# Reordered matmuls in the GLA state increments, and rescheduled last-head statistics at the start of the convolution phase

A Trainium2 kernel in raw Bass, reviewed for correctness before it was run.

## The reference

~~~python
import jax, jax.numpy as jnp
from jax import lax
import numpy as np
D_MODEL = 1024
BATCH = 1
SEQ = 4096
DEPTH = 1
CHUNK = 64
PLE_DIM = 256
GLA_HEADS = 4
GLA_DK = 64
GLA_DV = 128
GLA_WIDTH = GLA_HEADS * GLA_DV
GLA_QK = GLA_HEADS * GLA_DK
GATE_RANK = 16
GATE_TAU = 16.0
CONV_WIDTH = 512
CONV_K = 3
D_MIX = GLA_WIDTH + CONV_WIDTH
SPLITS = [GLA_QK, GLA_QK, GLA_WIDTH, GLA_WIDTH, GATE_RANK,
          CONV_WIDTH, CONV_WIDTH, CONV_WIDTH, CONV_WIDTH]
D_IN = int(sum(SPLITS))
EPS = 1e-6
kernel_name = "hybrid_gla_shortconv_block"
def _rmsnorm(x, w):
    xf = x.astype(jnp.float32)
    y = xf * lax.rsqrt(jnp.mean(xf * xf, axis=-1, keepdims=True) + EPS)
    return (y * w.astype(jnp.float32)).astype(x.dtype)
def _gla_chunked(q, k, v, log_a):
    b, s, h, dk = q.shape
    dv = v.shape[-1]
    nc = s // CHUNK
    qc = q.reshape(b, nc, CHUNK, h, dk).astype(jnp.float32)
    kc = k.reshape(b, nc, CHUNK, h, dk).astype(jnp.float32)
    vc = v.reshape(b, nc, CHUNK, h, dv).astype(jnp.float32)
    cum = jnp.cumsum(log_a.reshape(b, nc, CHUNK, h, dk).astype(jnp.float32), axis=2)
    cum_end = cum[:, :, -1:]
    k_dec = kc * jnp.exp(cum_end - cum)
    gamma = jnp.exp(cum_end[:, :, 0])
    d_state = jnp.einsum('bnchk,bnchv->bnhkv', k_dec, vc)
    def step(state, inp):
        g, ds = inp
        state = g[..., None] * state + ds
        return state, state
    init = jnp.zeros((b, h, dk, dv), jnp.float32)
    _, states = lax.scan(step, init, (jnp.moveaxis(gamma, 1, 0), jnp.moveaxis(d_state, 1, 0)))
    states = jnp.moveaxis(states, 0, 1)
    o = jnp.einsum('bnchk,bnhkv->bnchv', qc, states)
    return o.reshape(b, s, h, dv).astype(q.dtype)
def _causal_depthwise_conv(u, w, bias):
    up = jnp.pad(u, ((0, 0), (CONV_K - 1, 0), (0, 0)))
    s = u.shape[1]
    out = bias
    for j in range(CONV_K):
        out = out + w[j] * up[:, j:j + s]
    return out
def setup_inputs(seed: int = 0) -> dict:
    key = jax.random.key(seed)
    ks = jax.random.split(key, 16)
    f32 = jnp.float32
    x = jax.random.normal(ks[0], (BATCH, SEQ, D_MODEL), f32)
    p = jax.random.normal(ks[1], (DEPTH, BATCH, SEQ, PLE_DIM), f32)
    norm_w = 1.0 + 0.02 * jax.random.normal(ks[2], (DEPTH, D_MODEL), f32)
    w_in = jax.random.normal(ks[3], (DEPTH, D_MODEL, D_IN), f32) * D_MODEL ** -0.5
    w_alpha_up = jax.random.normal(ks[4], (DEPTH, GATE_RANK, GLA_QK), f32) * GATE_RANK ** -0.5
    b_alpha = 0.5 + 0.1 * jax.random.normal(ks[5], (DEPTH, GLA_QK), f32)
    gla_norm_w = 1.0 + 0.02 * jax.random.normal(ks[6], (DEPTH, GLA_DV), f32)
    conv_w = jax.random.normal(ks[7], (DEPTH, CONV_K, CONV_WIDTH), f32) * CONV_K ** -0.5
    conv_b = 0.02 * jax.random.normal(ks[8], (DEPTH, CONV_WIDTH), f32)
    w_out = jax.random.normal(ks[9], (DEPTH, D_MIX, D_MODEL), f32) * D_MIX ** -0.5
    w_ple = jax.random.normal(ks[10], (DEPTH, PLE_DIM, D_MODEL), f32) * PLE_DIM ** -0.5
    w_ple_gate = jax.random.normal(ks[11], (DEPTH, D_MODEL, D_MODEL), f32) * D_MODEL ** -0.5
    b_ple_gate = 0.02 * jax.random.normal(ks[12], (DEPTH, D_MODEL), f32)
    final_norm_w = 1.0 + 0.02 * jax.random.normal(ks[13], (D_MODEL,), f32)
    return {"x": x, "p": p, "norm_w": norm_w, "w_in": w_in, "w_alpha_up": w_alpha_up,
            "b_alpha": b_alpha, "gla_norm_w": gla_norm_w, "conv_w": conv_w, "conv_b": conv_b,
            "w_out": w_out, "w_ple": w_ple, "w_ple_gate": w_ple_gate, "b_ple_gate": b_ple_gate,
            "final_norm_w": final_norm_w}
def reference(x, p, norm_w, w_in, w_alpha_up, b_alpha, gla_norm_w, conv_w, conv_b,
              w_out, w_ple, w_ple_gate, b_ple_gate, final_norm_w):
    b, s, _ = x.shape
    idx = list(np.cumsum(SPLITS)[:-1])
    h = x
    for i in range(DEPTH):
        n = _rmsnorm(h, norm_w[i])
        z = n @ w_in[i]
        q, k, v, g_gla, a_low, cb, cc, cu, g_conv = jnp.split(z, idx, axis=-1)
        log_a = jax.nn.log_sigmoid((a_low @ w_alpha_up[i] + b_alpha[i]).astype(jnp.float32)) / GATE_TAU
        qh = q.reshape(b, s, GLA_HEADS, GLA_DK) * (GLA_DK ** -0.5)
        kh = k.reshape(b, s, GLA_HEADS, GLA_DK)
        vh = v.reshape(b, s, GLA_HEADS, GLA_DV)
        o_gla = _gla_chunked(qh, kh, vh, log_a.reshape(b, s, GLA_HEADS, GLA_DK))
        o_gla = _rmsnorm(o_gla, gla_norm_w[i]).reshape(b, s, GLA_WIDTH)
        y_gla = o_gla * jax.nn.silu(g_gla)
        y_conv = cb * _causal_depthwise_conv(cc * cu, conv_w[i], conv_b[i])
        y_conv = y_conv * jax.nn.silu(g_conv)
        h = h + jnp.concatenate([y_gla, y_conv], axis=-1) @ w_out[i]
        gate = jax.nn.sigmoid(h @ w_ple_gate[i] + b_ple_gate[i])
        h = h + gate * (p[i] @ w_ple[i])
    return _rmsnorm(h, final_norm_w)
_drawn_inputs = setup_inputs
def setup_inputs(seed=0):
    import zlib
    import numpy as np
    out = dict(_drawn_inputs(seed))
    spreads = {}
    factors = {'norm_w': 2.899,
     'b_alpha': 3.218,
     'gla_norm_w': 178.832,
     'conv_b': 67.267,
     'b_ple_gate': 200.0,
     'final_norm_w': 20.592,
     'w_ple_gate': 30.256,
     'p': 7.363,
     'w_ple': 7.373}
    for name, (base, spread) in spreads.items():
        noise = np.random.default_rng([zlib.crc32(name.encode()), seed]).standard_normal(out[name].shape)
        drawn = base * np.exp(spread * noise) if base else spread * noise
        out[name] = __import__('jax').numpy.asarray(drawn.astype(out[name].dtype))
    for name, factor in factors.items():
        out[name] = (out[name] * factor).astype(out[name].dtype)
    return out
~~~

## The kernel before

This version passed the check below.

Parts that the change does not touch are left out, as marked.

~~~python
from contextlib import ExitStack
import concourse.bass as bass
from concourse import mybir
P = 128
D_MODEL, SEQ = 1024, 4096
TB = 512
NB = SEQ // TB
KT = D_MODEL // P
HEADS, DK, DV = 4, 64, 128
QK, RANK, CHUNK = HEADS * DK, 16, 64
KA = QK + RANK
TT = TB // P
NCH = TB // CHUNK
PLE_K = 2
EPS = 1e-6
FIRST_LO = 3
SLOTS = 16
BIG = D_MODEL * 4
F32 = mybir.dt.float32
F32R = mybir.dt.float32r
ACT = mybir.ActivationFunctionType
ALU = mybir.AluOpType
GLA, CONV, OUT, GATE = range(4)
V_NORM, V_GLA, V_CW, V_CB, V_BG, V_FIN = 0, 8, 9, 21, 25, 33
N_VEC = 41
W_KA, W_V, W_Q, W_G, W_CONV, W_OUT, W_GATE, W_PLE, N_W = 0, 4, 8, 10, 14, 30, 38, 46, 48
KA_SLOT = 10
RING_ORDER = [10, 11, 12, 0, 1, 2, 3, 4, 5, 6, 7, 8, 9, 13, 14, 15]
# ... lines 29 to 36 left out
MAIN = (0, 1, 2)
O_BANK = (3, 4)
DS_BANK = (5, 6)
SMALL = 7
TURN = (0, 1, 2, 5, 6, 3, 4, 7)
STAT = 6
H_RECIP, H_SCALED, H_DONE = 1, 2, 3
C_CARRY, C_U, C_W0, C_W1, C_W2, C_GATED, C_DONE = range(1, 8)
TILES = {GLA: 14, CONV: 16, OUT: 8, GATE: 16}
def build(nc, xb, pb, w_ka, w_in, w_out, w_gate, w_ple, w_up, b_alpha, vectors, masks,
          out, y_scratch, h_scratch, r_scratch):
    with ExitStack() as ctx:
        def sb(name, shape, dt=F32):
            return ctx.enter_context(nc.sbuf_tensor(name, shape, dt))
        def sem(name):
            return ctx.enter_context(nc.semaphore(name))
        def over(name, shape, at, dt=F32):
            return nc.alloc_sbuf_tensor_at(name, shape, dt, offset=at)
        ps = [ctx.enter_context(nc.psum_tensor(f"bank{i}", [P, 512], F32)) for i in range(8)]
        wh_at = (nc.sbuf_base + 31) // 32 * 32
        WH = sb("WH", [P, SLOTS, KT, P], F32R)
        wl_at = wh_at + SLOTS * BIG
        WL = sb("WL", [P, SLOTS, KT, P], F32R)
        XH = sb("XH", [P, KT, TB], F32R)
        XL = sb("XL", [P, KT, TB], F32R)
# ... lines 62 to 70 left out
        R = sb("R", [P, TB])
        R_lo = over("R_lo", [P, TB], r_at, F32R)
        suffix, member = mask[:, 0:P], mask[:, P:P + 2]
        KAH = WH[:, KA_SLOT:KA_SLOT + 3].rearrange("p s k c -> p (s k c)")[:, 0:KT * KA].rearrange(
            "p (k c) -> p k c", k=KT)
        KAL = WL[:, KA_SLOT:KA_SLOT + 3].rearrange("p s k c -> p (s k c)")[:, 0:KT * KA].rearrange(
# ... lines 77 to 83 left out
        L = over("L", [P, TT, QK], wh_at + 15 * BIG)
# ... lines 85 to 87 left out
        ROW = TB * 4
# ... lines 89 to 100 left out
        PH = over("PH", [P, PLE_K, TB], a_at + 2 * ROW, F32R)
        PL = over("PL", [P, PLE_K, TB], a_at + 4 * ROW, F32R)
# ... lines 103 to 310 left out
        def _(pool):
# ... lines 312 to 331 left out
            def wait_slot_free(n):
                if n < W_CONV:
                    return
                if n < W_OUT:
                    s = slot_of(n)
                    if s >= 13:
                        pool.wait_ge(o_done, HEADS * NB)
                    elif s == KA_SLOT + 2:
                        pool.wait_ge(z_ready, 2 * NB)
                    elif s >= KA_SLOT:
                        wait_tile(pool, GLA, NB - 1, 3)
                    elif s < 4:
                        wait_tile(pool, GLA, NB - 1, 7)
                    else:
                        wait_tile(pool, GLA, NB - 1, 4 + s)
                elif n < W_PLE:
                    wait_tile(pool, CONV, NB - 1, n - W_OUT)
                else:
# ... lines 350 to 401 left out
        def _(pe):
            def big_tile(phase, b, i, acc_ap, products, after=None, waits=None):
# ... lines 404 to 406 left out
                for k in range(KT):
# ... lines 408 to 420 left out
                    if last:
                        mm.then_inc(x_free, 1)
                    elif k == KT - 1:
                        mm.then_inc(tile_done[phase], 1)
                    if after is not None:
                        after(k)
            def halfway(small):
                return lambda k: small() if k == 3 else None
            def stationary_w(slot):
                return lambda k: ((WH[:, slot, k], XH[:, k], True), (WL[:, slot, k], XH[:, k], True),
                                  (WH[:, slot, k], XL[:, k], True))
            def weights(b, n):
                if is_first(b):
                    pe.wait_ge(w_ready, n + 1)
            def mean_of(bank, src):
                return nc.tensor.matmul(ps[bank][:], ones[:].bitcast(F32), src, start=True, stop=True)
            def mean_of_split(bank, hi, lo):
                nc.tensor.matmul(ps[bank][:], ones[:], hi, start=True, stop=False)
                return nc.tensor.matmul(ps[bank][:], ones[:], lo, start=False, stop=True)
            def x_stats(s):
                if is_first(s):
                    pe.wait_ge(x_sum, 7)
                    mean_of(SMALL, R[:]).then_inc(x_mean, 1)
                else:
                    pe.wait_ge(x_split, s)
                    mean_of_split(SMALL, sum_hi[:], R_lo[:]).then_inc(x_mean, 1)
            def main_bank(b, i):
                if i >= 3:
                    pe.wait_ge(evacuated, 14 * b + i - 2)
                elif not is_first(b):
                    pe.wait_ge(evacuated, 14 * b - (1, 0, 2)[i] if i != 2 else 14 * b - 2)
                return ps[MAIN[i % 3]]
            def ka_tile(b, t, after=None):
                if is_first(b):
                    pe.wait_ge(w_ready, W_V)
                tok = slice(t * P, t * P + P)
                big_tile(GLA, b, t, main_bank(b, t)[:, 0:KA],
                         lambda k: ((XH[:, k, tok], KAH[:, k], True), (XH[:, k, tok], KAL[:, k], True),
                                    (XL[:, k, tok], KAH[:, k], True)), after)
            def v_tile(b, t, after=None):
                if is_first(b):
                    pe.wait_ge(w_ready, W_Q)
                tok = slice(t * P, t * P + P)
                bank = main_bank(b, 4 + t)[:, :].rearrange("p (s c) -> p s c", s=4)
                big_tile(GLA, b, 4 + t, bank,
                         lambda k: ((XH[:, k, tok], WH[:, 0:4, k], True), (XH[:, k, tok], WL[:, 0:4, k], True),
                                    (XL[:, k, tok], WH[:, 0:4, k], True)), after)
            def gla_tile(b, i, n, after=None, waits=None):
                weights(b, n)
                big_tile(GLA, b, i, main_bank(b, i)[:], stationary_w(slot_of(n)), after, waits)
            def pair_out(b, pair, c):
                half = c // (NCH // 2)
                if c == 0 and pair == 0:
                    pe.wait_ge(s_updated, 2 * NCH * (b + 1))
                elif pair == 1 and c % (NCH // 2) == 0:
                    pe.wait_ge(head_step, 3 * (4 * b + half) + H_SCALED)
                bank = ps[O_BANK[half]][:].rearrange("p (h c t) -> p h c t", h=2, c=NCH // 2)
                mm = nc.tensor.matmul(bank[:, :, c % (NCH // 2)], hist[:, c, pair], q_diag[pair][:, c],
                                      start=True, stop=True)
                if c % (NCH // 2) == NCH // 2 - 1:
                    mm.then_inc(o_done, 1)
            def head_stat(b, h):
                if h == 0 and is_last(b):
                    pe.wait_ge(gamma_ready, b + 1)
                elif h == 0:
                    pe.wait_ge(x_root, b + 2)
                elif h == 2 and is_last(b):
                    pe.wait_ge(head_root, 4 * b + h)
                elif h == 2:
                    pe.wait_ge(z_ready, 2 * b + 4)
                else:
                    pe.wait_ge(head_root, 4 * b + h)
                pe.wait_ge(head_split, 4 * b + h + 1)
                mean_of_split(SMALL, sum_hi[:], hsq_lo[:]).then_inc(head_mean, 1)
            def turn_a(b):
                pe.wait_ge(evacuated, 14 * b + 4)
                if is_first(b):
                    pe.wait_ge(x_root, 1)
                else:
                    pe.wait_ge(head_root, 4 * (b - 1) + 2)
                for t in range(TT):
                    mm = nc.tensor.transpose(ps[SMALL][0:RANK, t * P:t * P + P], ka_sb[:, t, QK:KA], ident[:])
                mm.then_inc(aT_done, 1)
            def logits(b, i):
                for t in range(2 * i, 2 * i + 2):
                    mm = nc.tensor.matmul(ps[SMALL][:, (t % 2) * QK:(t % 2) * QK + QK],
                                          aT[:, t * P:t * P + P], wup[:], start=True, stop=True)
                mm.then_inc(z_done, 1)
            def suffix_sums(b, i):
                for t in range(2 * i, 2 * i + 2):
                    mm = nc.tensor.matmul(ps[SMALL][:, (t % 2) * QK:(t % 2) * QK + QK],
                                          suffix, L[:, t], start=True, stop=True)
                mm.then_inc(cum_done, 1)
            def chunk_sums(b):
                for f in range(2):
                    for t in range(TT):
                        mm = nc.tensor.matmul(ps[SMALL][:, f * NCH + 2 * t:f * NCH + 2 * t + 2],
                                              L[:, t, f * P:f * P + P], member, start=True, stop=True)
                mm.then_inc(gm_done, 1)
            def increments(b, c):
                for h in range(HEADS):
                    for ch in (c, c + 1):
                        rows = slice(CHUNK * (ch % 2), CHUNK * (ch % 2) + CHUNK)
                        mm = nc.tensor.matmul(
                            ps[DS_BANK[ch % 2]][DK * (h % 2):DK * (h % 2) + DK, (h // 2) * DV:(h // 2) * DV + DV],
                            ka_sb[rows, ch // 2, h * DK:h * DK + DK],
                            v_sb[rows, ch // 2, h * DV:h * DV + DV], start=True, stop=True)
                        if h == HEADS - 1:
                            mm.then_inc(ds_done, 1)
            def increment_waits(b, c):
                if c == 0:
                    pe.wait_ge(kdec, 2 * b + 2)
                    pe.wait_ge(evacuated, 14 * b + 8)
                if not (is_first(b) and c == 0):
                    pe.wait_ge(s_updated, 2 * (NCH * b + c))
            def gla(b):
                tail = not is_first(b)
                ka_tile(b, 0, (lambda c: pair_out(b - 1, 0, c)) if tail else None)
                ka_tile(b, 1)
                if tail:
                    head_stat(b - 1, 0)
                ka_tile(b, 2)
                ka_tile(b, 3, halfway(lambda: head_stat(b - 1, 1)) if tail else None)
                def second_logits():
                    pe.wait_ge(z_ready, 2 * b + 1)
                    logits(b, 1)
                def stat2():
                    if tail:
                        head_stat(b - 1, 2)
                def first_sums():
                    if tail:
                        pe.wait_ge(head_root, 4 * b)
                    else:
                        pe.wait_ge(z_ready, 2)
                    pe.wait_ge(loga, b + 1)
                    suffix_sums(b, 0)
                def gammas():
                    pe.wait_ge(decay, 2 * b + 2)
                    chunk_sums(b)
                v_tile(b, 0, halfway(lambda: turn_a(b)))
                pe.wait_ge(aT_ready, b + 1)
                logits(b, 0)
                v_tile(b, 1, (lambda c: pair_out(b - 1, 1, c)) if tail else None)
                second_logits()
                v_tile(b, 2, halfway(stat2))
                if tail:
                    head_stat(b - 1, 3)
                v_tile(b, 3)
                gla_tile(b, 8, W_Q)
                gla_tile(b, 9, W_Q + 1, halfway(first_sums))
                pe.wait_ge(decay, 2 * b + 1)
                suffix_sums(b, 1)
                gla_tile(b, 10, W_G, halfway(gammas))
                if not is_last(b):
                    pe.wait_ge(gamma_ready, b + 1)
                    x_stats(b + 1)
                gla_tile(b, 11, W_G + 1, waits=lambda k: increment_waits(b, 0) if k == 7 else None)
                increments(b, 0)
                gla_tile(b, 12, W_G + 2, halfway(lambda: increments(b, 2)),
                         lambda k: increment_waits(b, {3: 2, 7: 4}[k]) if k in (3, 7) else None)
                increments(b, 4)
                gla_tile(b, 13, W_G + 3, halfway(lambda: increments(b, 6)),
                         lambda k: increment_waits(b, 6) if k == 3 else None)
            def conv(b):
                for t in range(16):
                    n = W_CONV + t
                    weights(b, n)
                    if is_first(b) and t < 8:
                        if t < 3:
                            pe.wait_ge(evacuated, 14 * NB - (1, 0, 2)[t])
                        elif t < 5:
                            pe.wait_ge(s_updated, 2 * NCH * NB)
                        elif t < 7:
                            pe.wait_ge(head_step, 3 * (HEADS * NB - 7 + t) + H_SCALED)
                        else:
                            pe.wait_ge(head_root, HEADS * NB)
                    else:
                        wait_conv_read(4 * b - 2 + t // 4, t % 4)
                    big_tile(CONV, b, t, ps[TURN[t % 8]][:], stationary_w(slot_of(n)),
                             (lambda k: last_heads(t, k)) if is_first(b) else None)
            def last_heads(t, k):
                last = NB - 1
                if t == 0:
                    pair_out(last, 0, k)
                    if k == KT - 1:
                        head_stat(last, 0)
                elif t == 1 and k == KT - 1:
                    head_stat(last, 1)
                elif t == 2 and k >= 4:
                    pair_out(last, 1, k - 4)
                elif t == 3 and k == 3:
                    head_stat(last, 2)
                elif t == 3 and k >= 4:
                    pair_out(last, 1, k)
                elif t == 4 and k == 3:
                    head_stat(last, 3)
            def wait_conv_read(j, kind):
                if kind == 0:
                    pe.wait_ge(cc_copied, j + 1)
                elif kind == 1:
                    pe.wait_ge(conv_step, 7 * j + C_U)
                elif kind == 2:
                    pe.wait_ge(silu_ready, j + 1)
                else:
                    pe.wait_ge(conv_step, 7 * j + C_GATED)
            def out_proj(b):
                for m in range(KT):
                    weights(b, W_OUT + m)
                    if is_first(b):
                        wait_conv_read(4 * NB - 2 + m // 4, m % 4)
                    else:
                        pe.wait_ge(h_ready, 8 * (b - 1) + m + 1)
                    big_tile(OUT, b, m, ps[TURN[m]][:], stationary_w(slot_of(W_OUT + m)))
            def wait_out_read(bank):
                pe.wait_ge(h_ready, 8 * (NB - 1) + TURN.index(bank) + 1)
            def gate(b, odd=0):
                for m in range(KT):
                    if is_first(b) and m == 0:
                        pe.wait_ge(w_ready, N_W)
                    if m == 0:
                        pe.wait_ge(p_hi, 2 * (b + 1))
                        pe.wait_ge(p_lo, 2 * (b + 1))
                    if is_first(b) and m < 3:
                        wait_out_read(3 + m)
                    else:
                        pe.wait_ge(gated, 8 * b + m - 2 if m >= 3 else 8 * b - (1, 0, 2)[m])
                    bank = ps[3 + m % 3][:]
                    for k in range(PLE_K):
                        s = slot_of(W_PLE + k)
                        nc.tensor.matmul(bank, WH[:, s, m], PH[:, k], start=(k == 0), stop=False)
                        nc.tensor.matmul(bank, WL[:, s, m], PH[:, k], start=False, stop=False)
                        mm = nc.tensor.matmul(bank, WH[:, s, m], PL[:, k], start=False, stop=(k == PLE_K - 1))
                    mm.then_inc(tile_done[GATE], 1)
                    weights(b, W_GATE + m)
                    if is_first(b) and m < 3:
                        wait_out_read(m)
                    else:
                        pe.wait_ge(gate_ready, 8 * b + m - 2 if m >= 3 else 8 * b - (1, 0, 2)[m])
                    big_tile(GATE, b, 2 * m + 1, ps[m % 3][:], stationary_w(slot_of(W_GATE + m)))
                    if m == 0 and not is_first(b):
                        out_stats(b - 1)
            def out_stats(b):
                pe.wait_ge(out_sum, 8 * (b + 1))
                mean_of(STAT, acc[:]).then_inc(out_mean, 1)
            pe.wait_ge(memsets, 5)
            pe.wait_ge(consts_loaded, 80)
            x_stats(0)
            over_blocks(pe, gla, apart=2)
            over_blocks(pe, conv)
            over_blocks(pe, out_proj)
            over_blocks(pe, gate, pair=True)
            out_stats(NB - 1)
        @block.scalar
        def _(act):
            def split_hi(step, src, phase):
                for k in range(KT):
                    if phase in (GLA, CONV):
                        act.wait_ge(n_ready, 8 * step + k + 1)
                    elif k % 2 == 0:
                        act.wait_ge(raw_loaded[k // 2], 16 * (step + 1))
                    if not (isinstance(step, int) and step == 0):
                        act.wait_ge(x_free, 8 * (step - 1) + k + 1)
                    nc.scalar.activation(XH[:, k], src[:, k], ACT.Copy).then_inc(x_hi, 1)
            def x_squares(s, ks):
                for k in ks:
                    if k % 2 == 0:
                        act.wait_ge(raw_loaded[k // 2], 16 * (s + 1))
                    if k >= 2 or not is_first(s):
                        act.wait_ge(x_sum, 7 * s + (max(1, k - 2) if k >= 2 else 0))
                    if k == 0 and not is_first(s):
                        act.wait_ge(z_done, 2 * s)
                    nc.scalar.activation(sq[:, k % 2], raw[:, k], ACT.Square).then_inc(x_sq, 1)
            def x_sum_out(s):
                act.wait_ge(x_sum, 7 * (s + 1))
                nc.scalar.activation(sum_hi[:], R[:], ACT.Copy).then_inc(x_sum_hi, 1)
            def x_rms(s):
                act.wait_ge(x_mean, s + 1)
                nc.scalar.activation(R[:], ps[SMALL][:], ACT.Sqrt, bias=eps[:], scale=1.0 / D_MODEL).then_inc(
                    x_root, 1)
            def evacuate(b, i, dst, src, func=ACT.Copy, scale=1.0):
                wait_tile(act, GLA, b, i)
                nc.scalar.activation(dst, src, func, scale=scale).then_inc(evacuated, 1)
            def ka_out(b, t):
                if not is_first(b):
                    act.wait_ge(ds_done, NCH * b)
                evacuate(b, t, ka_sb[:, t], ps[MAIN[t % 3]][:, 0:KA])
            def v_out(b, t):
                if not is_first(b):
                    act.wait_ge(ds_done, NCH * b)
                evacuate(b, 4 + t, v_sb[:, t], ps[MAIN[(4 + t) % 3]][:])
            def q_out(b, t):
                if not is_first(b):
                    act.wait_ge(o_done, HEADS * b)
                wait_tile(act, GLA, b, 8 + t)
                for odd in range(2):
# ... lines 716 to 877 left out
        def _(dve):
# ... lines 879 to 883 left out
            def x_sums(s, ks):
                for k in ks:
                    dve.wait_ge(x_sq, 8 * s + k + 1)
                    if k > 1:
                        dve.wait_ge(x_sum, 7 * s + k - 1)
                    elif s > 0:
                        dve.wait_ge(r_stored, 16 * s)
                    nc.vector.tensor_tensor(R[:], sq[:, 0] if k == 1 else R[:], sq[:, k % 2], ALU.add).then_inc(
# ... lines 892 to 898 left out
            def normalise(step, ks):
                for k in ks:
                    if k % 2 == 0:
                        dve.wait_ge(raw_loaded[k // 2], 16 * (step + 1))
                    nc.vector.scalar_tensor_tensor(out=raw[:, k], in0=raw[:, k],
                                                   scalar=vec[:, V_NORM + k:V_NORM + k + 1], in1=R[:],
                                                   op0=ALU.mult, op1=ALU.mult).then_inc(n_ready, 1)
            def split_squares(b, h):
                dve.wait_ge(head_sq, 4 * b + h + 1)
                nc.vector.tensor_tensor(hsq_lo[:], hsq[:], sum_hi[:].bitcast(F32), ALU.subtract).then_inc(
# ... lines 909 to 935 left out
                    dve.wait_ge(kdec, 2 * b)
                z = L[:].rearrange("p t c -> p (t c)")
                nc.vector.scalar_tensor_tensor(out=tmp[:].rearrange("p i c -> p (i c)"), in0=z, scalar=-1.0,
                                               in1=z, op0=ALU.mult, op1=ALU.min).then_inc(z_neg, 1)
            def log_decay(b):
                dve.wait_ge(z_log, b + 1)
                z = L[:].rearrange("p t c -> p (t c)")
                nc.vector.scalar_tensor_tensor(out=z, in0=z, scalar=0.0,
                                               in1=tmp[:].rearrange("p i c -> p (i c)"),
                                               op0=ALU.min, op1=ALU.subtract).then_inc(loga, 1)
            def decay_k(b, i):
                dve.wait_ge(decay, 2 * b + i + 1)
                k = ka_sb[:, 2 * i:2 * i + 2, 0:QK]
                nc.vector.tensor_tensor(k, k, tmp[:, i].rearrange("p (t c) -> p t c", t=2), ALU.mult).then_inc(
                    kdec, 1)
            def state(b, ch):
                dve.wait_ge(ds_done, NCH * b + ch + 1)
                if ch == 0:
                    dve.wait_ge(gamma_ready, b + 1)
                    if not is_first(b):
                        dve.wait_ge(o_done, HEADS * b)
                if not (is_first(b) and ch == 0):
                    dve.wait_ge(s_updated, 2 * (NCH * b + ch))
                for f in range(2):
                    nc.vector.scalar_tensor_tensor(out=hist[:, ch, f], in0=hist[:, (ch - 1) % NCH, f],
                                                   scalar=gamma[:, f, ch:ch + 1],
                                                   in1=ps[DS_BANK[ch % 2]][:, f * DV:f * DV + DV],
                                                   op0=ALU.mult, op1=ALU.add).then_inc(s_updated, 1)
            def gla(b):
                tail = not is_first(b)
                nxt = not is_last(b)
                if tail:
                    split_squares(b - 1, 0)
                    split_squares(b - 1, 1)
                    head(b - 1, 0)
                    head(b - 1, 1)
                add_bias(b, 0)
                if tail:
                    split_squares(b - 1, 2)
                add_bias(b, 1)
                minus_abs(b)
                if tail:
                    split_squares(b - 1, 3)
                    head(b - 1, 2)
                    head(b - 1, 3)
                if is_first(b):
                    x_sums(1, range(1, 4))
                log_decay(b)
                if is_first(b):
                    x_sums(1, range(4, 6))
                decay_k(b, 0)
                if is_first(b):
                    x_sums(1, range(6, 8))
                    x_split_1()
                decay_k(b, 1)
                if nxt:
                    x_recip(b + 1)
                    dve.wait_ge(x_rstd, b + 2)
                else:
                    dve.wait_ge(r_loaded, 16)
                normalise(b + 1, range(0, 2))
                state(b, 0)
                state(b, 1)
                normalise(b + 1, range(2, 6))
                state(b, 2)
                state(b, 3)
                normalise(b + 1, range(6, 8))
                for ch in range(4, NCH):
                    state(b, ch)
                split_lo(b + 1, raw)
            def conv(b):
                for j in range(4):
                    n = 4 * b + j
                    if not is_first(b):
                        dve.wait_ge(conv_step, 7 * (n - 4) + C_W2)
                        nc.vector.tensor_copy(u[:, j, 0:2], u[:, j, TB:TB + 2]).then_inc(conv_step, 1)
                    else:
                        nc.vector.memset(u[:, j, 0:2], 0.0).then_inc(conv_step, 1)
                    if is_first(b) and j == 0:
                        split_squares(NB - 1, 0)
                        split_squares(NB - 1, 1)
                        head(NB - 1, 0)
                        head(NB - 1, 1)
                        split_squares(NB - 1, 2)
                    dve.wait_ge(conv_step, 7 * n + C_CARRY)
                    wait_tile(dve, CONV, b, 4 * j + 1)
                    dve.wait_ge(cc_copied, n + 1)
                    nc.vector.tensor_tensor(u[:, j, 2:2 + TB], ccs[:], ps[TURN[(4 * j + 1) % 8]][:],
                                            ALU.mult).then_inc(conv_step, 1)
                    dve.wait_ge(conv_step, 7 * n + C_U)
                    w = V_CW + 3 * j
                    nc.vector.tensor_scalar(cv[:], u[:, j, 0:TB], vec[:, w:w + 1],
                                            vec[:, V_CB + j:V_CB + j + 1], ALU.mult, ALU.add).then_inc(conv_step, 1)
                    for i in (1, 2):
                        dve.wait_ge(conv_step, 7 * n + C_W0 + i - 1)
                        nc.vector.scalar_tensor_tensor(out=cv[:], in0=u[:, j, i:i + TB],
                                                       scalar=vec[:, w + i:w + i + 1], in1=cv[:],
                                                       op0=ALU.mult, op1=ALU.add).then_inc(conv_step, 1)
                    if is_first(b) and j == 0:
                        head(NB - 1, 2)
                    if j == 3:
                        split_lo(NB + b + 1, raw)
                    wait_tile(dve, CONV, b, 4 * j + 3)
                    dve.wait_ge(conv_step, 7 * n + C_W2)
                    nc.vector.tensor_tensor(cv[:], cv[:], ps[TURN[(4 * j + 3) % 8]][:], ALU.mult).then_inc(
                        conv_step, 1)
                    if is_first(b) and j == 0:
                        split_squares(NB - 1, 3)
                        head(NB - 1, 3)
                    dve.wait_ge(conv_step, 7 * n + C_GATED)
                    dve.wait_ge(silu_ready, n + 1)
                    dve.wait_ge(y_stored[j % 2], 16 * (2 * NB + 2 * b + j // 2))
                    nc.vector.tensor_tensor(y_sb[:, j % 2], cv[:], sgc[:], ALU.mult).then_inc(conv_step, 1)
                    if j == 1 and not is_last(b):
                        dve.wait_ge(r_loaded, 16 * (b + 2))
                        normalise(NB + b + 1, range(KT))
            def out_proj(b):
                for m in range(KT):
                    if m == KT - 1:
                        if is_last(b):
                            split_p_lo(0)
                        split_lo(2 * NB + b + 1, raw)
                    wait_tile(dve, OUT, b, m)
                    dve.wait_ge(xt_loaded[m % 4], 16 * (2 * b + m // 4 + 1))
                    nc.vector.tensor_tensor(xt[:, m % 4], xt[:, m % 4], ps[TURN[m]][:], ALU.add).then_inc(
                        h_ready, 1)
            def split_p_lo(b):
                dve.wait_ge(p_hi, 2 * (b + 1))
                for k in range(PLE_K):
                    nc.vector.tensor_tensor(PL[:, k], p_raw[:, k], PH[:, k].bitcast(F32), ALU.subtract).then_inc(
                        p_lo, 1)
            def gate(b, odd=0):
                def add_square(m):
                    dve.wait_ge(out_sq, 8 * b + m + 1)
                    if m == 0:
                        if is_first(b):
                            for c in range(4):
                                dve.wait_ge(h_stored[c], 16 * 2 * NB)
                        else:
                            dve.wait_ge(out_mean, b)
                        nc.vector.tensor_copy(acc[:], osq[:, 0]).then_inc(out_sum, 1)
                    else:
                        dve.wait_ge(out_sum, 8 * b + m)
                        nc.vector.tensor_tensor(acc[:], acc[:], osq[:, m % 2], ALU.add).then_inc(out_sum, 1)
                for m in range(KT):
                    if m == KT - 1 and not is_last(b):
                        split_p_lo(b + 1)
                        split_lo(3 * NB + b + 1, raws[1 - odd])
                    wait_tile(dve, GATE, b, 2 * m)
                    dve.wait_ge(gate_ready, 8 * b + m + 1)
                    if not (is_first(b) and m == 0):
                        dve.wait_ge(mixed, 8 * b + m)
                    nc.vector.tensor_tensor(t_sb[:], gt[:, m % 2], ps[3 + m % 3][:], ALU.mult).then_inc(gated, 1)
                    dve.wait_ge(gated, 8 * b + m + 1)
                    nc.vector.tensor_tensor(raws[odd][:, m], raws[odd][:, m], t_sb[:], ALU.add).then_inc(mixed, 1)
                    if m >= 1:
                        add_square(m - 1)
                    if m == 0 and not is_first(b):
                        final_norm(b - 1, 1 - odd)
                add_square(KT - 1)
            def final_norm(b, odd):
                dve.wait_ge(out_root, b + 1)
                nc.vector.reciprocal(R[:], R[:]).then_inc(out_rstd, 1)
                dve.wait_ge(out_rstd, b + 1)
                for m in range(KT):
                    nc.vector.scalar_tensor_tensor(out=raws[odd][:, m], in0=raws[odd][:, m],
                                                   scalar=vec[:, V_FIN + m:V_FIN + m + 1], in1=R[:],
                                                   op0=ALU.mult, op1=ALU.mult).then_inc(out_norm, 1)
            dve.wait_ge(memsets, 5)
            x_sums(0, range(1, KT))
            x_recip(0)
            dve.wait_ge(consts_loaded, 80)
            dve.wait_ge(x_rstd, 1)
            normalise(0, range(KT))
            dve.wait_ge(x_lo, FIRST_LO)
            split_lo(0, raw, range(FIRST_LO, KT))
            over_blocks(dve, gla, apart=2)
            over_blocks(dve, conv)
            over_blocks(dve, out_proj)
            over_blocks(dve, gate, pair=True)
            final_norm(NB - 1, 1)
def kernel(x, p, norm_w, w_in, w_alpha_up, b_alpha, gla_norm_w, conv_w, conv_b,
           w_out, w_ple, w_ple_gate, b_ple_gate, final_norm_w):
    import numpy as np
    import concourse.bacc as bacc
    from concourse.bass_utils import run_bass_kernel_spmd
    def blocks(a):
        return np.ascontiguousarray(np.asarray(a).reshape(NB, TB, -1, P).transpose(0, 3, 2, 1))
    def tiles(w):
        w = np.asarray(w)
        return np.ascontiguousarray(w.reshape(w.shape[0] // P, P, -1, P).transpose(2, 1, 0, 3)).reshape(
            w.shape[1] // P, P, -1)
    def cols(v):
        return np.asarray(v).reshape(-1, P).T
    w = np.asarray(w_in)[0]
    q, k, v, g, a, cb, cc, cu, gc = np.split(w, np.cumsum([256, 256, 512, 512, 16, 512, 512, 512]), axis=1)
    ka = np.concatenate([k, a], axis=1).reshape(KT, P, KA).transpose(1, 0, 2)
    conv = np.stack([m.reshape(D_MODEL, 4, P) for m in (cc, cu, gc, cb)], axis=2).reshape(D_MODEL, 4 * 512)
    ple = np.asarray(w_ple)[0].reshape(PLE_K, P, D_MODEL)
    r = np.arange(P)
    same = (r[:, None] // CHUNK) == (r[None, :] // CHUNK)
    tau = 16.0
    masks = np.concatenate([(same & (r[:, None] > r[None, :])) / tau,
                            ((r[:, None] // CHUNK) == np.arange(2)[None, :]) / tau, np.eye(P)],
                           axis=1).astype(np.float32)
    cw = np.asarray(conv_w)[0].reshape(3, 4, P).transpose(2, 1, 0).reshape(P, 12)
    vectors = np.concatenate([cols(np.asarray(norm_w)[0]), cols(np.asarray(gla_norm_w)[0]), cw,
                              cols(np.asarray(conv_b)[0]), cols(np.asarray(b_ple_gate)[0]),
# ... lines 1144 to 1153 left out
    args = [nc.dram_tensor(n, a.shape, F32, kind="ExternalInput").ap() for n, a in arrays.items()]
    args.append(nc.dram_tensor("out_dram", (NB, P, KT, TB), F32, kind="ExternalOutput").ap())
    args.append(nc.dram_tensor("y_scratch", (NB, P, KT, TB), F32).ap())
    args.append(nc.dram_tensor("h_scratch", (NB, P, KT, TB), F32).ap())
    args.append(nc.dram_tensor("r_scratch", (NB, P, TB), F32).ap())
# ... lines 1159 to 1163 left out
~~~

## The change

The state-increment matmuls of a chunk pair now run in a serpentine order over heads, so that consecutive matmuls across a head boundary stay on the same 64 rows of the array and the same PSUM bank. At the start of the convolution phase, VectorE splits the last head's squares before it waits for the fourth convolution tile. TensorE takes the matching mean two k-steps later, so the split should be ready when it arrives. The arithmetic is meant to stay the same; only the issue order changes.

~~~diff
--- before.py
+++ after.py
@@ -518,9 +518,9 @@
                                               L[:, t, f * P:f * P + P], member, start=True, stop=True)
                 mm.then_inc(gm_done, 1)
             def increments(b, c):
                 for h in range(HEADS):
-                    for ch in (c, c + 1):
+                    for ch in ((c, c + 1) if h % 2 == 0 else (c + 1, c)):
                         rows = slice(CHUNK * (ch % 2), CHUNK * (ch % 2) + CHUNK)
                         mm = nc.tensor.matmul(
                             ps[DS_BANK[ch % 2]][DK * (h % 2):DK * (h % 2) + DK, (h // 2) * DV:(h // 2) * DV + DV],
                             ka_sb[rows, ch // 2, h * DK:h * DK + DK],
@@ -611,9 +611,9 @@
                 elif t == 3 and k == 3:
                     head_stat(last, 2)
                 elif t == 3 and k >= 4:
                     pair_out(last, 1, k)
-                elif t == 4 and k == 3:
+                elif t == 4 and k == 5:
                     head_stat(last, 3)
             def wait_conv_read(j, kind):
                 if kind == 0:
                     pe.wait_ge(cc_copied, j + 1)
@@ -1032,16 +1032,16 @@
                                                        scalar=vec[:, w + i:w + i + 1], in1=cv[:],
                                                        op0=ALU.mult, op1=ALU.add).then_inc(conv_step, 1)
                     if is_first(b) and j == 0:
                         head(NB - 1, 2)
+                        split_squares(NB - 1, 3)
                     if j == 3:
                         split_lo(NB + b + 1, raw)
                     wait_tile(dve, CONV, b, 4 * j + 3)
                     dve.wait_ge(conv_step, 7 * n + C_W2)
                     nc.vector.tensor_tensor(cv[:], cv[:], ps[TURN[(4 * j + 3) % 8]][:], ALU.mult).then_inc(
                         conv_step, 1)
                     if is_first(b) and j == 0:
-                        split_squares(NB - 1, 3)
                         head(NB - 1, 3)
                     dve.wait_ge(conv_step, 7 * n + C_GATED)
                     dve.wait_ge(silu_ready, n + 1)
                     dve.wait_ge(y_stored[j % 2], 16 * (2 * NB + 2 * b + j // 2))
~~~

## The check

The check is the build for the chip, then a run in the instruction-level simulator with its race detector on. The run must end, and the outputs must be finite and agree with the reference within bounds. The ways it can end:

A. it passes
B. a data race: two accesses to the same memory (SBUF, PSUM or DRAM) that nothing orders, a PSUM bank conflict among them
C. a semaphore race: a wait that different increments can meet, or an increment or clear that is not ordered with a wait and can change what the wait sees
D. deadlock or hang: instructions wait on each other for ever, whether the build finds the cycle, the simulator stops, or the run times out
E. NaN or inf turns up in an output or on the way
F. wrong values: finite, but they differ from the reference by more than the check allows
G. a read of memory that was never written or still holds another tile's data, or an access out of bounds
H. the build refuses the kernel: no space, an operand or instruction that the hardware rules do not allow, or a check of the builder such as low-precision accumulation
I. the chip stops the program with an error

## The review, before the run

**Increment order against `ds_done` (highest risk).** `increments(b, c)` writes chunk `c` to bank 5 and chunk `c + 1` to bank 6. `mm.then_inc(ds_done, 1)` is attached whenever `h == HEADS - 1`. The last head is h = 3, which is odd, so its order is now `(c + 1, c)`. For c = 0 the PE stream is:

- h0: ch0, ch1
- h1: ch1, ch0
- h2: ch0, ch1
- h3: ch1 (`ds_done` becomes 8b + 1), then ch0 (`ds_done` becomes 8b + 2)

The consumer is `state(b, ch)`, which waits `dve.wait_ge(ds_done, NCH * b + ch + 1)`. For ch = 0 that is 8b + 1. This value now means that chunk 1 is complete, while the h3 matmul of chunk 0 is still to finish. That matmul writes `ps[5][64:128, 128:256]`. `state(b, 0)` reads `ps[5][:, 0:128]` at f = 0 and `ps[5][:, 128:256]` at f = 1. The f = 1 read covers exactly the bytes still being written. The f = 0 read hits the same bank and the same two upper quadrants, which the Trainium skill's PSUM page describes as a collision even at disjoint columns.

**Does another wait close it?** `state` also waits on `gamma_ready`, `o_done` of the previous block and its own `s_updated`. None of these follows the last matmul of this pair. PE program order puts the h3/ch0 matmul after the increment, so the increment cannot cover it. The old order `(c, c + 1)` made the first increment belong to chunk `c`, and the wait was then exact.

**Is it reached in time as well as in order?** At c = 6, PE passes `increment_waits(b, 6)` when `s_updated` reaches 2(8b + 6), which is after `state(b, 5)`. VectorE goes straight from `state(b, 5)` to `state(b, 6)` and has only `ds_done >= 8b + 7` left to wait for. It wakes on the h3/ch7 matmul while h3/ch6 is in flight into bank 5. The same hole exists for c = 0, 2 and 4 in every block. Odd chunks are safe, because they wait for the second increment.

**Other `ds_done` users.** `ka_out` and `v_out` wait for `NCH * b`, a whole block. The total is still 8 per block, so these are unaffected.

**PSUM flags and tiles.** Every increment matmul has `start=True, stop=True` and nothing accumulates. Chunk parity still fixes both the row half and the bank, so two row halves never write one bank. This is safe.

**Moved `split_squares(NB - 1, 3)`.** It now follows `head(NB - 1, 2)` and precedes the wait for CONV tile 3. It needs `head_sq`, which needs the last `o_done`. PE issues that from `pair_out(last, 1, 7)` at t = 3, k = 7. Tiles 3 and 4 on PE wait for no result of the first `C_GATED` product, so the visible code shows no new cycle. `head_sq` comes from hidden ScalarE code; the old order already needed it before `head_stat(last, 3)` could pass. `hsq_lo` is rewritten only after `head(NB - 1, 2)`, which should follow the head-2 mean. `cv` is not touched by the split.

**Moved `head_stat(last, 3)`.** Going from k = 3 to k = 5 in tile 4 keeps it after the head-2 mean. Bank 7 is next used by tile 7, which waits `head_root, HEADS * NB`. The count of `head_mean` is unchanged.

**Build, shapes, numerics.** Operands, dtypes and sizes are the same, and matmuls to different outputs commute. A stale first-block read could also show as a read of memory that was never written, but the unordered access should be reported first.

The place that deserves the least trust is the h = 3 pair in `increments`, against the `ds_done` wait in `state` for even chunks.

A 3%, B 88%, C 2%, D 2%, E 1%, F 2%, G 1%, H 0%, I 1%

Forecast: B

## The result

The version failed with a data race.

~~~text
PsumBankConflict: PSUM bank conflict (core 0): DVE READ(bank5) and the earlier PE WRITE(bank5) both use PSUM bank 5, partitions 64-95, and nothing orders them: the earlier instruction is PE instruction #319 and engine DVE is only synchronized with PE instructions through #318. Two engines may not access one 2048-byte PSUM bank within the same 32-partition quadrant at the same time, reads included and whether or not their bytes overlap (here partitions 64-127 on PE and 0-127 on DVE): the bank is one single-ported RAM per partition and the hardware does not arbitrate. On trn2 the NEFF runs to completion and NRT reports TRAINIUM_NC_ERROR_TYPE_PSUM_COLLISION (NRT_EXEC_COMPLETED_WITH_ERR, code 1004), a colliding read can return corrupted data and a colliding Activation or DVE write is mostly dropped; measured for every pairing of a PE write, an Activation read or write and a DVE read or write in one block, clean across quadrants and across banks. Order the two with a semaphore wait, or put them on different banks. (neuron-cc's scheduler fences such pairs, in a pass concourse does not run; Tile serializes the accesses to each PSUM bank.)
Prior Instruction I-1522 :  PE Matmult out=[dt.float32@bank5_set+32896:[[512, 64], [1, 128]]] in=[dt.float32@v_sb_53_set+384:[[2048, 64], [1, 128]], dt.float32@ka_sb_58_set+192:[[1088, 64], [1, 64]]] start_tensor_calc=True stop_tensor_calc=True tile_size=(64, 64) tile_position=(0, 64)  update:S[ds_done]++1
Current Instruction I-7885 : DVE TensorScalarPtr wait:S[gamma_ready]>=1 out=[dt.float32@hist_54_set:[[2048, 128], [1, 128]]] in=[dt.float32@hist_54_set+1792:[[2048, 128], [1, 128]], dt.float32@gamma_set:[[16, 128], [1, 1]], dt.float32@bank5_set:[[512, 128], [1, 128]]] op0=AluOpType.mult reverse0=False op1=AluOpType.add reverse1=False apply_transpose=False is_tensor_scalar_addr=False is_scalar_tensor_tensor=True is_tensor_tensor_scan=False negate_second_output=False  update:S[s_updated]++1
~~~

## The repair

A later version passed the same check. Against the failing version:

~~~diff
--- before.py
+++ after.py
@@ -513,19 +513,19 @@
                 mm.then_inc(cum_done, 1)
             def chunk_sums(b):
                 for f in range(2):
                     for t in range(TT):
                         mm = nc.tensor.matmul(ps[SMALL][:, f * NCH + 2 * t:f * NCH + 2 * t + 2],
                                               L[:, t, f * P:f * P + P], member, start=True, stop=True)
                 mm.then_inc(gm_done, 1)
             def increments(b, c):
                 for h in range(HEADS):
-                    for ch in ((c, c + 1) if h % 2 == 0 else (c + 1, c)):
+                    for ch in (c, c + 1):
                         rows = slice(CHUNK * (ch % 2), CHUNK * (ch % 2) + CHUNK)
                         mm = nc.tensor.matmul(
                             ps[DS_BANK[ch % 2]][DK * (h % 2):DK * (h % 2) + DK, (h // 2) * DV:(h // 2) * DV + DV],
                             ka_sb[rows, ch // 2, h * DK:h * DK + DK],
                             v_sb[rows, ch // 2, h * DV:h * DV + DV], start=True, stop=True)
                         if h == HEADS - 1:
                             mm.then_inc(ds_done, 1)
             def increment_waits(b, c):
                 if c == 0:
~~~

## Why

**The faulty lines.** `increments(b, c)` fills bank 5 with the even chunk and bank 6 with the odd one. It signals both with the same counter: `if h == HEADS - 1:` then `mm.then_inc(ds_done, 1)`. The counter carries no chunk name; its value has a meaning only through issue order. The consumer relies on that order: `state(b, ch)` waits with `dve.wait_ge(ds_done, NCH * b + ch + 1)`.

The change made the order `((c, c + 1) if h % 2 == 0 else (c + 1, c))`. The signalling head is h = 3, which is odd, so chunk `c + 1` signals first and chunk `c` second.

**Decoding the report.**

- The earlier access writes `bank5_set+32896`. Since 32896 = 64 × 512 + 128, that is partitions 64-127, columns 128-255, which is an odd head with `h // 2` = 1.
- Its operands start at `v_sb_53_set+384` = 3 × 128 and `ka_sb_58_set+192` = 3 × 64. Both start at partition 0 with `ch // 2` = 0. This is head 3, chunk 0.
- The later access writes hist at offset 0 and reads it at 1792 = 7 × 256, so it is chunk 0, f = 0, taking chunk 7's slot as predecessor. `gamma_ready]>=1` is `b + 1` with b = 0.

**Order of events in the first block, c = 0.** The PE order ends with h3/chunk 1, then h3/chunk 0. The first raises `ds_done` to 1, and `state(0, 0)` waits for exactly 1. VectorE is therefore ordered after PE's work up to h3/chunk 1, while h3/chunk 0 may still have to write bank 5. This fits "only synchronized with PE instructions through #318" beside the unordered #319.

The reported f = 0 read covers columns 0-127, so it shares no bytes with the write. The conflict is over the bank in partitions 64-127. The f = 1 read of columns 128-255, which follows with no further `ds_done` wait, would cover the written bytes themselves.

**No other wait helps.** In this trip the `o_done` and `s_updated` waits are skipped by `is_first(b)`. PE itself passes `pe.wait_ge(gamma_ready, b + 1)` before it issues these increments, so `gamma_ready` cannot follow them.

**The repair.** It restores `for ch in (c, c + 1):`. The h3/chunk `c` matmul again raises `ds_done` to `NCH * b + c + 1`. By then every other head's matmul for that chunk has been issued before it, and the next matmul goes to bank 6. This makes the wait exact again; it is a cure and does not merely quiet the detector.

The moved `split_squares(NB - 1, 3)` and the `k == 5` condition are not in the repair diff. They stand in the later version that passed, so they have nothing to do with this failure.

**Not settled.** The run names one conflict. Chunks 2, 4 and 6 and the later blocks have the same order by the code, but no report shows them. Whether any output value would have been wrong is not shown. Keeping the alternating order and making even chunks wait for the second increment of the pair might also work; not run.

## On a chip

By the Trainium skill's PSUM page, a TensorE write and a VectorE read that overlap in time in one bank and quadrant raise `PSUM_COLLISION`, end the run with status 1004 and mostly give the reader wrong data, even at disjoint columns. The f = 1 read could also see the old contents if it came before the write landed. Nothing shown measures whether this kernel's two accesses would really overlap on a chip, since the wake-up time of VectorE against the end of the last matmul was not timed.

## The review in hindsight

The review was right in both letter and mechanism. The deciding step was to write out the PE stream head by head and attach a value to each increment: "h3: ch1 (`ds_done` becomes 8b + 1), then ch0 (`ds_done` becomes 8b + 2)". It then set that against `dve.wait_ge(ds_done, NCH * b + ch + 1)`. It named the exact region, `ps[5][64:128, 128:256]`, and said that the f = 0 read collides by bank and quadrant although its columns differ. That is the access the tool reported.

One step was thinner than it should have been. "None of these follows the last matmul of this pair" was true, but it was stated for `gamma_ready`, `o_done` and `s_updated` with no line quoted to support it. The lines were there: PE's own `pe.wait_ge(gamma_ready, b + 1)` stands before `increments(b, 0)` in every block but the last, the `o_done` wait asks only for `HEADS * b`, and the `s_updated` wait asks only for updates of earlier chunks.

## What to carry to other kernels

When one semaphore counts matmul completions for several buffers, each count means a particular buffer only through the producer's issue order. If a change reorders the producers, list which instruction raises the counter to each value and compare that with every consumer's wait. An increment on a matmul covers that matmul and earlier ones, never the one issued after it. For PSUM, make the comparison by bank and 32-partition quadrant, since reads and writes of different columns there by different engines still conflict.
